# A change to a kernel

A Trainium2 kernel in raw Bass. Each change is traced through the code before it is run; then its result is given, and at the end why.

## The inputs

From the reference program:

~~~python
D_MODEL = 1024
BATCH = 1
SEQ = 512
DEPTH = 2
HEAD_DIM = 64
N_GROUP_HEADS = 4
GROUP_WIDTH = N_GROUP_HEADS * HEAD_DIM
MIX_WIDTH = 4 * GROUP_WIDTH
MLA_Q_RANK = 256
MLA_KV_RANK = 128
MLA_NOPE = 64
MLA_ROPE = 32
MLA_V = 64
SWA_KV_HEADS = 2
SWA_WINDOW = 128
IDX_HEADS = 8
IDX_DIM = 32
DSA_TOPK = 256
FOX_HEADS = 4
D_FF = 4 * D_MODEL
ROPE_THETA = 10000.0
Q_BLOCK = 128
EPS = 1e-6
IN_SPLITS = (
    MLA_Q_RANK, MLA_KV_RANK, MLA_ROPE,
    GROUP_WIDTH, SWA_KV_HEADS * HEAD_DIM, SWA_KV_HEADS * HEAD_DIM,
    GROUP_WIDTH, GROUP_WIDTH, GROUP_WIDTH, IDX_HEADS * IDX_DIM, IDX_DIM, IDX_HEADS,
    GROUP_WIDTH, GROUP_WIDTH, GROUP_WIDTH, FOX_HEADS,
)
IN_WIDTH = sum(IN_SPLITS)
DEPTH_2 = 1
HEADS_PER_GROUP = 8
ATTN_GROUPS = ((128, 1), (512, 4), (2048, 16))
N_GROUPS = len(ATTN_GROUPS)
N_ATTN_HEADS = N_GROUPS * HEADS_PER_GROUP
ATTN_WIDTH = HEADS_PER_GROUP * HEAD_DIM
QKV_WIDTH = N_GROUPS * 3 * ATTN_WIDTH
BLOCK = 128
POOL_WINDOWS = (2, 4, 8, 16)
def setup_inputs(seed=0):
    out = dict(first_inputs(seed))
    for name, value in second_inputs(seed + 1).items():
        if name != "x":
            out[name + "_2"] = value
    return out
def setup_inputs(seed=0):
    import zlib
    import numpy as np
    out = dict(_drawn_inputs(seed))
    spreads = {}
    factors = {'mla_q_norm': 8.0,
     'mla_kv_norm': 6.039,
     'swa_sinks': 8.0,
     'fox_b_f': 2.867,
     'norm_g_2': 3.683,
     'b_ada_2': 8.0,
     'pool_scale_2': 3.308}
    for name, (base, spread) in spreads.items():
        noise = np.random.default_rng([zlib.crc32(name.encode()), seed]).standard_normal(out[name].shape)
        drawn = base * np.exp(spread * noise) if base else spread * noise
        out[name] = __import__('jax').numpy.asarray(drawn.astype(out[name].dtype))
    for name, factor in factors.items():
        out[name] = (out[name] * factor).astype(out[name].dtype)
    return out
~~~

## The kernel

This version passes the check below. Parts that the changes do not touch are left out, as marked.

~~~python
from contextlib import ExitStack
import itertools
import math
import numpy as np
import concourse.bass as bass
from concourse import mybir
F32 = mybir.dt.float32
F32R = mybir.dt.float32r
BF16 = mybir.dt.bfloat16
ALU = mybir.AluOpType
ACT = mybir.ActivationFunctionType
AX = mybir.AxisListType
P = 128
D_MODEL = 1024
SEQ = 512
DEPTH = 2
TT = SEQ // P
# ... lines 18 to 39 left out
HALF_K = KT // 2
RAW_SLOTS = 4
SPLIT_SLOTS = 2
JOB_IDX, JOB_A, JOB_B, JOB_C, JOB_D, JOB_V = range(6)
# ... lines 44 to 46 left out
FFN_JOB = OUT_JOB + 2
FFN_GROUPS = 4
UP_JOBS = 2
# ... lines 50 to 53 left out
NP = len(PRODUCTS)
P_A11, P_A12, P_S2, P_S1, P_S3, P_S4, P_A22 = range(NP)
# ... lines 56 to 60 left out
def ffn_pieces():
    order = [("U", 0, n) for n in range(4)]
    for g in range(FFN_GROUPS):
        more = g + 1 < FFN_GROUPS
# ... lines 65 to 105 left out
QK_NO, PT_NO, TAKER = number_turns()
# ... lines 107 to 130 left out
    at = {}
# ... lines 132 to 166 left out
    half = dim // 2
# ... lines 168 to 174 left out
    before = np.where(j > i, 0.0, NEG)
# ... lines 176 to 263 left out
        at = dict(zip(ROLES, (MORE_RAW, s[0], s[1], s[2], s[3])))
# ... lines 265 to 267 left out
        at = roles[-1]
# ... lines 269 to 289 left out
    counts, at = [0] * (RAW_SLOTS + 1), {}
    def add(key, slot, parts=1):
        counts[slot] += 16 * parts
        at[key] = counts[slot]
# ... lines 294 to 318 left out
        self.nc, self.at = nc, at
    def place(self, name, shape, dt=F32):
# ... lines 321 to 324 left out
        self.at = -(-self.at // LINE) * LINE
def build(nc, A, out):
    ctx = ExitStack()
    with ctx:
# ... lines 329 to 357 left out
        X = base.place("X", [P, TT, D_MODEL])
# ... lines 359 to 446 left out
        xn2 = room.place("xn2", [P, TT, D_MODEL])
# ... lines 448 to 461 left out
        def again(at, name, dt=F32, shape=(P, 4, SEQ)):
# ... lines 463 to 478 left out
        var2, root2, rstd2, newton2 = (room.place(n, [P, 2, TT]) for n in ("var2", "root2", "rstd2", "newton2"))
# ... lines 480 to 484 left out
        S = ctx.enter_context(nc.psum_tensor("S", [P, 4, 512], F32))
# ... lines 486 to 526 left out
        mod_filled, mod_taken, scaled_ready = sem("mod_filled"), sem("mod_taken"), sem("scaled_ready")
        half_squared, xn2_ready = sem("half_squared"), sem("xn2_ready")
# ... lines 529 to 541 left out
        def blocks_upto(a, l, g):
            return (l * FFN_GROUPS + g) * (1 if a in WHOLE else 2)
# ... lines 544 to 546 left out
        def wait_source(eng, l, piece, hh):
# ... lines 548 to 550 left out
            elif PRODUCTS[n][1][0] == "T":
                eng.wait_ge(sum_made[PRODUCTS[n][1]], 2 * (l * FFN_GROUPS + g) + hh + 1)
# ... lines 553 to 563 left out
        def wait_taken(eng, l, g, p, r=1):
            eng.wait_ge(sum_taken, 2 * product_no(l, g, p) + r + 1)
        def wait_raw_free(sp, l, slot_c):
            g = FFN_GROUPS - 1
            if slot_c == 1:
                wait_product_split(sp, l, g, P_S2)
                sp.wait_ge(sum_made["T1"], 2 * (l * FFN_GROUPS + g) + 2)
                sp.wait_ge(sum_made["T4"], 2 * (l * FFN_GROUPS + g) + 2)
            else:
                wait_product_split(sp, l, g, (P_S1, None, P_S3, P_A22)[slot_c])
# ... lines 574 to 601 left out
        def second_loads(sp):
            for job in range(OUT2 + 2):
                for half in range(2):
                    c = 2 * job + half
                    if c < RAW_SLOTS:
                        wait_raw_free(sp, DEPTH - 1, c)
                    else:
                        sp.wait_ge(low_ready, PIECE0 + c + 1)
# ... lines 610 to 616 stand in the diff
                    sp.dma_start(bias_near[:], skewed(0, B2_H, 0, 2 * P)).then_inc(bias_loaded, 16)
                    sp.wait_ge(mod_filled, 2)
                    sp.dma_start(pool_w, A["pool_w_2"][0].rearrange("g c e -> c g e")).then_inc(pool_w_loaded, 16)
                    sp.wait_ge(x_scaled, 1)
# ... lines 621 to 627 left out
            for t in range(TT):
                for half, ready in enumerate((left_ready, out_ready)):
                    at = slice(512 * half, 512 * half + 512)
                    sp.wait_ge(ready, t + 1)
                    sp.dma_start(out[0, P * t:P * t + P, at], X[:, t, at]).then_inc(out_saved, 16)
# ... lines 633 to 646 left out
            return v.rearrange("p (n w) -> p n w", w=P if g else 2 * P)
        SCALED_ORDER = [(0, 1), (1, 1), (2, 0), (3, 0), (0, 0), (1, 0), (2, 1), (3, 1)]
        def second_squares(act, first, end):
            for no, (t, half) in enumerate(SCALED_ORDER):
# ... lines 651 to 659 stand in the diff
                                   accum_out=halves[:, half, n, t:t + 1]).then_inc(half_squared, 1)
        def second_scalar(act, last_piece):
            def ahead(job, half):
                c = 2 * (job + 1) + half
                s = raw_slot(DEPTH, c)
                if job + 1 < OUT2 + 1:
                    act.wait_ge(raw_loaded[s], LOADED[DEPTH, c])
# ... lines 667 to 672 left out
                else:
                    act.wait_ge(half_used, DEPTH * LAYER_JOBS + job + 1 - (2 if job >= OUT2 else 0))
                act.activation(w_hi[:, c % SPLIT_SLOTS], raw[:, s], ACT.Copy).then_inc(high_ready, 1)
            second_squares(act, 6, 8)
            act.wait_ge(var_ready, DEPTH + 1)
# ... lines 678 to 687 left out
            def exponentials2(g, i):
# ... lines 689 to 691 left out
                for e in range(2):
                    part = own(g, by_tile(g, prob2[:, it % 2, e, :]), blocks)
                    for n in range(tiles):
                        h = 2 * (tile0 + n) + e
                        ins = act.activation(part[:, n, :], part[:, n, :], ACT.Exp,
# ... lines 697 to 705 left out
            def merge_exponentials(no):
                act.wait_ge(combine_max, no)
                act.activation(part_a[:], part_a[:], ACT.Exp)
                act.activation(part_b[:], part_b[:], ACT.Exp).then_inc(combine_exp, 1)
            def side2():
                for g in B2_GROUPS:
                    for before, now in host_order(g):
                        if before is not None:
                            take_odd(g, before)
                        if now is not None:
                            exponentials2(g, now)
                        yield
                        if before is not None:
# ... lines 719 to 759 left out
            def left_half(t):
                act.wait_ge(tail_rooted, t + 1)
                act.activation(X[:, t, 0:512], left_rows[:, t, :], ACT.Copy, scale=rstd[:, t:t + 1]).then_inc(left_ready, 1)
            for j in range(2):
                at = slice(512 * j, 512 * j + 512)
                for t in range(TT):
                    act.wait_ge(x_added, TT * j + t + 1)
                    act.activation(xn2[:, t, at], X[:, t, at], ACT.Square, scale=D_MODEL ** -0.5,
                                   accum_out=halves[:, j, 0, t:t + 1]).then_inc(half_squared, 1)
                    if j:
                        if t:
                            left_half(t - 1)
                        act.wait_ge(var_ready, DEPTH + 1 + t + 1)
                        act.activation(std[:, t:t + 1], var[:, t:t + 1], ACT.Sqrt).then_inc(std_ready, 1)
            left_half(TT - 1)
        def second_vector(dve, step, root, normal_rows):
# ... lines 776 to 779 left out
            def scaled_row(t):
                dve.wait_ge(std_ready, DEPTH + 1 + t + 1)
# ... lines 782 to 787 left out
                dve.scalar_tensor_tensor(X[:, t, 512:D_MODEL], X[:, t, 512:D_MODEL], r, gain_row[:, 512:D_MODEL],
                                         ALU.mult, ALU.mult).then_inc(out_ready, 1)
            def gate_weights():
                for half in range(2):
                    c = 2 * (OUT2 + 1) + half
                    s = raw_slot(DEPTH, c)
                    dve.wait_ge(raw_loaded[s], LOADED[DEPTH, c])
# ... lines 795 to 797 left out
            total = newton2[:]
            step.done(dve.tensor_tensor(total, halves[:, 0], halves[:, 1], ALU.add))
            dve.tensor_scalar(var2[:, 1, :], total[:, 1, :], 1.0 / D_MODEL, EPS, ALU.mult, ALU.add)
            step.done(dve.tensor_scalar(var2[:, 0, :], total[:, 0, :], 1.0 / D_MODEL, None, ALU.mult))
            step.done(dve.scalar_tensor_tensor(var2[:, 0, :], var2[:, 1, :], EPS, var2[:, 0, :], ALU.mult, ALU.add))
# ... lines 803 to 810 stand in the diff
                        at = slice(512 * n, 512 * n + 512)
                        ins = dve.tensor_tensor(gate_row[:, at], G[:, 2 + n, :], gate_row[:, at], ALU.add)
                    ins.then_inc(mod_taken, 1)
                if t == 0:
                    dve.wait_ge(mod_filled, 1)
                    step.done(dve.tensor_tensor(mod[:], G[:, 1, 0:2 * KT], mod_b[:], ALU.add))
# ... lines 817 to 822 stand in the diff
                                  ALU.subtract).then_inc(tr_drained, 1)
            def row_maxima(g, i):
                it = item_base(g) + i
                _, m, tile0, tiles, blocks = ITEMS2[g][i]
# ... lines 827 to 836 left out
                for e in range(2):
                    heads = slice(2 * tile0 + e, 2 * (tile0 + tiles) + e - 1, 2)
                    ins = dve.tensor_reduce(head_max[:, g, m, heads], own(g, by_tile(g, prob2[:, it % 2, e, :]), blocks),
                                            AX.X, ALU.max)
# ... lines 841 to 850 left out
            def take_output(g, i):
# ... lines 852 to 855 left out
                rows = sum_b if g == 2 else sum_a
                dve.tensor_copy(rows[:, m, 2 * HD * tile0:2 * HD * tile0 + n], S[:, 2 * (it % 2), 0:n]).then_inc(o_drained, 1)
# ... lines 858 to 860 left out
            def combine(no, m_a, d_a, m_b, d_b, last):
# ... lines 862 to 864 left out
                dve.wait_ge(combine_exp, no)
# ... lines 866 to 875 left out
                for rows, part in ((sum_a, part_a), (sum_b, part_b)):
                    for t in range(TT):
                        ins = dve.tensor_tensor(heads_of(rows[:, t, ov]), heads_of(rows[:, t, ov]),
                                                part[:, t, :].unsqueeze(2).broadcast_to([P, B2_H, HD]), ALU.mult)
# ... lines 880 to 883 left out
            for t in range(TT):
                ins = dve.scalar_tensor_tensor(X[:, t, :], X[:, t, :], rstd2[:, 1, t:t + 1], gain_row[:], ALU.mult, ALU.mult)
            ins.then_inc(x_scaled, 1)
            dve.wait_ge(bias_loaded, 3 * 16)
            for gn, g in enumerate(B2_GROUPS):
                for before, now in host_order(g):
                    if before is not None:
                        take_even(g, before)
                    if now is not None:
                        row_maxima(g, now)
                    if before is not None:
# ... lines 895 to 917 left out
            for g, w in enumerate(POOL_WINDOWS):
# ... lines 919 to 957 left out
            for j in range(2):
                at = slice(512 * j, 512 * j + 512)
                for t in range(TT):
                    dve.wait_ge(bank_filled, unit2(OUT2 + j) + t + 1)
                    if not j:
# ... lines 963 to 965 left out
                        dve.tensor_tensor(X[:, t, at], X[:, t, at], tmp, ALU.add).then_inc(x_added, 1)
                        dve.wait_ge(x_added, t + 1)
                        dve.tensor_tensor(left_rows[:, t, :], X[:, t, at], gain_row[:, at], ALU.mult)
                        continue
                    dve.tensor_tensor(X[:, t, at], X[:, t, at], G[:, t, :], ALU.add).then_inc(x_added, 1)
# ... lines 971 to 978 left out
        def second_tensor(pe, three, product, in_rows, in_columns, turn):
# ... lines 980 to 993 left out
            for t in range(TT):
                pe.wait_ge(xn2_ready, t + 1)
                for k in range(HALF_K):
                    ins = pe.transpose(S[:, k, P * t:P * t + P], xn2[:, t, P * k:P * k + P], ident)
                    if t == TT - 1:
                        ins.then_inc(tr_filled, 1)
            pe.wait_ge(mod_taken, 1)
            def column_ready(k):
                pe.wait_ge(tr_drained, TR2_NORM + k + 1 + PAIR_CREDIT)
# ... lines 1003 to 1008 stand in the diff
                _, m, tile0, tiles, blocks = ITEMS2[g][i]
                if it >= 2:
                    pe.wait_ge(o_drained, OV0 + it - 1 + PAIR_CREDIT)
                q = slice(P * m, P * m + P)
# ... lines 1013 to 1020 left out
            def give_probs(g, i):
# ... lines 1022 to 1024 left out
                for e, filled in enumerate((even2_filled, odd2_filled)):
# ... lines 1026 to 1046 left out
            def side2():
                for gn, g in enumerate(B2_GROUPS):
                    all_drained(QKV + 3 * gn + 3)
                    for before, now in host_order(g):
                        if before is not None:
                            give_probs(g, before)
                        if now is not None:
                            give_scores(g, now)
                        yield
                        if before is not None:
# ... lines 1057 to 1064 left out
            for gn, g in enumerate(B2_GROUPS):
                for s in range(3):
                    job = QKV + 3 * gn + s
                    rows = every_fourth(h_hi, h_lo) if g else in_rows(h_hi, h_lo)
                    product(unit2(job), piece2(job), rows if s == 2 else in_columns(h_hi, h_lo),
# ... lines 1070 to 1094 left out
            for e in range(2):
                for half, (hi, lo) in enumerate(((at_hi, at_lo), (pt_hi, pt_lo))):
# ... lines 1097 to 1141 left out
        def _(sp):
            def cols(w, l, half, c0, c1, k0=0):
                rows = slice((k0 + half * HALF_K) * P, (k0 + (half + 1) * HALF_K) * P)
                return w[bass.ds(l, 1), rows, c0:c1].rearrange("l (k p) n -> p (l k) n", p=P)
# ... lines 1146 to 1149 left out
            for l in range(DEPTH):
                number = l * LAYER_PIECES
                for c in range(FIRST_GROUP_PIECE):
# ... lines 1153 to 1167 left out
                    if c == 0 and l == 0:
                        for t in range(TT):
                            sp.dma_start(X[:, t, :], A["x"][0, P * t:P * t + P, :]).then_inc(x_loaded[t], 16)
# ... lines 1171 to 1211 left out
                def load_down(g, role):
                    rows = D_MODEL * g + 512 * (role in ("B21", "B22"))
                    n0 = 512 * (role in ("B11", "B21"))
                    slot = role_slot(l, g, role)
                    sp.dma_start(raw_at(slot), A["w_down"][l, rows:rows + 512, n0:n0 + 512].rearrange("(k p) n -> p k n", p=P)
                                 ).then_inc(raw_loaded[slot], 16)
                def load_modulation(count):
                    if l < DEPTH - 1:
# ... lines 1220 to 1240 left out
                for g in range(1, FFN_GROUPS):
                    sums = 2 * (l * FFN_GROUPS + g)
# ... lines 1243 to 1245 left out
                    wait_product_split(sp, l, g - 1, P_S3)
# ... lines 1247 to 1250 left out
                    wait_product_split(sp, l, g - 1, P_S4)
# ... lines 1252 to 1259 left out
                    wait_product_split(sp, l, g - 1, P_A22)
# ... lines 1261 to 1265 left out
                if l == DEPTH - 1:
# ... lines 1267 to 1270 left out
        def _(pool):
            pool.sem_inc(low_ready, RAW_SLOTS)
            def split_low(l, number, c, n=512):
                pool.wait_ge(high_ready, number + 1)
                for k in range(0, HALF_K, 2):
                    part = slice(k, k + 2)
                    ins = pool.tensor_tensor(w_lo[:, c % SPLIT_SLOTS, part, 0:n], raw[:, raw_slot(l, c), part, 0:n],
                                             w_hi[:, c % SPLIT_SLOTS, part, 0:n].bitcast(F32), ALU.subtract)
# ... lines 1279 to 1285 left out
            def scale_probs(i, done):
                pool.wait_ge(inv_ready, done + (NB + i + 1))
                part = prob[:, i % 2, :, 0:P * len(key_tiles(i))]
                inverse = inv_sum[:, i % 4, :].unsqueeze(2).broadcast_to([P, 2, part.shape[2]])
                pool.tensor_tensor(part, part, inverse, ALU.mult).then_inc(prob_scaled, 1)
            for l in range(DEPTH):
# ... lines 1292 to 1300 left out
                def up_low(g, n):
                    f = FFN_AT["U", g, n]
                    for hh in range(2):
                        part = slice(2 * hh, 2 * hh + 2)
                        pool.wait_ge(ffn_high, l * LAYER_HALVES + 2 * f + hh + 1)
                        pool.tensor_tensor(w_lo[:, f % SPLIT_SLOTS, part], raw_at(up_slot(l, g, n))[:, part],
                                           w_hi[:, f % SPLIT_SLOTS, part].bitcast(F32), ALU.subtract).then_inc(ups_low, 1)
                def weights_sum(g, name, minuend, place, t2_half):
                    for hh in range(2):
                        part = slice(2 * hh, 2 * hh + 2)
                        pool.wait_ge(sum_made["T2"], t2_half + hh + 1)
                        pool.tensor_tensor(raw_at(place)[:, part], raw_at(minuend)[:, part],
                                           raw_at(role_slot(l, g, "T2"))[:, part], ALU.subtract).then_inc(sum_made[name], 1)
                for g in range(FFN_GROUPS):
                    t2_half = 2 * (l * FFN_GROUPS + g)
# ... lines 1316 to 1320 left out
                        weights_sum(g, "T1", role_slot(l, g, "B22"), role_slot(l, g, "B11"), t2_half)
                    if g + 1 < FFN_GROUPS:
                        up_low(g + 1, 0)
                    if g + 1 < FFN_GROUPS:
                        wait_product_split(pool, l, g, P_S1)
# ... lines 1326 to 1331 stand in the diff
        @block.scalar
        def _(act):
            def split_high(l, c, jobs_before, n=512):
                s = raw_slot(l, c)
                act.wait_ge(raw_loaded[s], LOADED[l, c])
                if l and c < 2:
                    wait_summed(act, l - 1, FFN_GROUPS - 1, (P_S4, P_A22)[c])
# ... lines 1339 to 1343 left out
            def square_sum(t, first=0, end=D_MODEL, to=sumsq):
                return act.activation(junk[:, t, first:end], X[:, t, first:end], ACT.Square, accum_out=to[:, t:t + 1])
# ... lines 1346 to 1348 left out
            def high_T(gain, tr, first=0, end=KT):
                for k in range(first, end):
                    act.wait_ge(tr_filled, tr + (k + 1))
                    scale = 1.0 if gain is None else gain[:, k:k + 1]
# ... lines 1353 to 1361 left out
            for l in range(DEPTH):
# ... lines 1363 to 1365 left out
                def ahead(job, half):
                    if job == OUT_JOB + 1:
                        weight_high(half)
                        return
                    split_high(l, 2 * (job + 1) + half, jobs + (job + 1), A_W if job == JOB_IDX else 512)
                def weight_half(f, hh):
                    part = slice(2 * hh, 2 * hh + 2)
# ... lines 1373 to 1388 left out
                    act.activation(w_hi[:, f % SPLIT_SLOTS, part], piece_source(l, FFN_ORDER[f])[:, part], ACT.Copy
                                   ).then_inc(ffn_high, 1)
                def weight_high(f):
                    for hh in range(2):
                        weight_half(f, hh)
                def rows_out(job, t, parts):
# ... lines 1395 to 1397 left out
                    if job == JOB_A:
                        for n, (at, width) in enumerate(((0, 256), (256, 128))):
# ... lines 1400 to 1406 left out
                def rows_parts(job, t):
# ... lines 1408 to 1410 left out
                    rows = {JOB_IDX: rows_idx, JOB_B: rows_b, JOB_A: rows_a, JOB_V: rows_v, JOB_C: rows_c}[job]
                    return [(rows[:, t, :], G[:, t, 0:PROJ_N[job]])]
# ... lines 1413 to 1502 left out
                else:
                    high_T(gain1, tr + TR_NORM1, 0, HALF_K)
                    last_piece()
                    wait_taken(act, l - 1, FFN_GROUPS - 1, P_A22)
# ... lines 1507 to 1525 left out
                def take_qk(p, units_now):
                    for n in units_now:
                        m, (what, _, at), no = head_width(p), qk_places(p)[n], QK_NO[p, n]
                        if TAKER[no]:
                            act.wait_ge(turn_filled, turns + (no + 1))
                            act.activation(qkT[0:m, p % 2, at, :], G[0:m, turn_bank(no), :], ACT.Copy,
# ... lines 1532 to 1545 left out
                def part_high(part):
# ... lines 1547 to 1549 left out
                    ins = act.activation(w_hi[:, c % SPLIT_SLOTS, part], raw[:, raw_slot(l, c), part], ACT.Copy)
                    if part.stop == HALF_K:
# ... lines 1552 to 1589 left out
                def up_tile(g, j, t):
                    no = TT * (FFN_JOB + UP_JOBS * g + j) + t + 1
                    act.wait_ge(bank_filled, unit + no)
                    tile = hidden[:, 2 * j:2 * j + 2, t, :]
                    act.activation(tile, G[:, t, :].rearrange("p (h n) -> p h n", h=2), ACT.Relu).then_inc(bank_drained, 1)
                    act.wait_ge(bank_drained, unit + no + UNITS_CREDIT)
                    act.activation(tile, tile, ACT.Square).then_inc(squared, 1)
                def block_high(g, a, hh=None):
                    part = slice(0, HALF_K) if hh is None else slice(2 * hh, 2 * hh + 2)
                    if a[0] == "S":
                        act.wait_ge(sum_made[a], blocks_upto(a, l, g) + (hh or 0) + 1)
                    else:
                        tiles = TT * (2 * (l * FFN_GROUPS + g) + (a != "A11"))
                        act.wait_ge(squared, tiles + (HALF_K if hh is None else 2 * hh + 2))
                    if a == "S4":
                        wait_summed(act, l, g, P_A11)
                    if a == "A11" and g:
                        wait_summed(act, l, g - 1, P_S4)
                    act.activation(high_of[a][:, part], sum_of[a][:, part], ACT.Copy).then_inc(act_high[a], 1)
                def products_high(g):
                    at = lambda p: FFN_AT["P", g, p]
                    more, last = g + 1 < FFN_GROUPS, l == DEPTH - 1
                    up_tile(g, 1, 3)
                    weight_half(at(P_A12), 0)
                    block_high(g, "A12", 1)
                    block_high(g, "S2", 1)
                    weight_half(at(P_A12), 1)
                    weight_high(at(P_S2))
                    block_high(g, "S1")
                    weight_high(at(P_S1))
                    block_high(g, "A22")
                    weight_half(at(P_S3), 0)
                    block_high(g, "S4")
                    weight_half(at(P_S3), 1)
                    if more:
                        up = lambda n: FFN_AT["U", g + 1, n]
                        weight_high(up(0))
                        weight_high(at(P_S4))
                        weight_high(up(1))
                        weight_high(at(P_A22))
                        for t in range(3):
                            up_tile(g + 1, 0, t)
                        weight_high(up(2))
                        up_tile(g + 1, 0, 3)
                        first_blocks_high(g + 1)
# ... lines 1635 to 1643 stand in the diff
                    else:
                        wait_taken(act, l, g, P_S3)
                        for t in (2, 3):
# ... lines 1647 to 1655 stand in the diff
                            left_square(t)
                def left_square(t):
                    act.activation(junk_left[:, t, :], X[:, t, 0:512], ACT.Square, accum_out=sumsq_left[:, t:t + 1])
                def first_blocks_high(g):
# ... lines 1660 to 1662 left out
                def second_blocks_high(g):
                    weight_high(FFN_AT["P", g, P_A11])
# ... lines 1665 to 1669 left out
                weight_high(FFN_AT["U", 0, 2])
                for t in range(TT):
                    up_tile(0, 0, t)
                weight_high(FFN_AT["U", 0, 3])
                first_blocks_high(0)
                second_blocks_high(0)
                for g in range(FFN_GROUPS):
                    products_high(g)
                def last_piece(l=l):
                    split_high(l + 1, 1, 0, 512 if l == DEPTH - 1 else IDX_W)
            second_scalar(act, last_piece)
        @block.vector
        def _(dve):
# ... lines 1683 to 1702 left out
            def normal_rows(norm_no, root_no, rows):
                inverse_norms(norm_no, root_no)
                for t in range(TT):
                    ins = dve.tensor_scalar(rows[:, t, :], X[:, t, :], rstd[:, t:t + 1], None, ALU.mult)
                return ins
            def low_T(gain, hi_no, first=0, end=KT):
                for k in range(first, end):
                    dve.wait_ge(hi_ready, hi_no + (k + 1))
                    scale = 1.0 if gain is None else gain[:, k:k + 1]
                    dve.scalar_tensor_tensor(h_lo[:, k, :], S[:, k % 4, :], scale, h_hi[:, k, :].bitcast(F32),
                                             ALU.mult, ALU.subtract).then_inc(tr_drained, 1)
            def rotate(rows, table, heads, half, first=0, end=TT):
                shape = [P, end - first, heads, half]
                x1, x2 = rows[:, first:end, :, 0:half], rows[:, first:end, :, half:2 * half]
# ... lines 1717 to 1727 left out
            for l in range(DEPTH):
# ... lines 1729 to 1754 left out
                def top_rounds(count=None):
                    if count is None:
# ... lines 1757 to 1813 left out
                def window_maxima(n):
# ... lines 1815 to 1817 left out
                    step.done(dve.tensor_reduce(neg_max[:, half, :], S[:, 2 * half:2 * half + 2, 0:width], AX.X, ALU.max,
# ... lines 1819 to 1878 left out
                for n in range(IDX_PRODUCTS):
# ... lines 1880 to 1883 left out
                    part = S[:, n % 4, 0:P * (qt + 1)]
                    if h == 0:
                        dve.tensor_scalar(acc, part, w, None, ALU.mult).then_inc(idx_drained, 1)
                    else:
                        dve.wait_ge(idx_drained, l * IDX_PRODUCTS + (n + IDX_CREDIT))
                        dve.scalar_tensor_tensor(acc, part, w, acc, ALU.mult, ALU.add).then_inc(idx_drained, 1)
# ... lines 1890 to 1910 left out
                def take_qk(p, units_now):
                    for n in units_now:
                        m, (what, _, at), no = head_width(p), qk_places(p)[n], QK_NO[p, n]
                        if not TAKER[no]:
                            dve.wait_ge(turn_filled, turns + (no + 1))
                            dve.tensor_scalar(qkT[0:m, p % 2, at, :], G[0:m, turn_bank(no), :], score_scale(p) if what == "q" else 1.0,
                                              None, ALU.mult).then_inc(even_drained, 1)
                def row_maxima(i):
                    width, half = P * len(key_tiles(i)), i % 2
                    dve.wait_ge(score_filled, score0 + (i + 1))
                    dve.tensor_reduce(neg_max[:, half, :], S[:, 2 * half:2 * half + 2, 0:width], AX.X, ALU.max,
# ... lines 1922 to 1963 left out
                def add_to_x(first_unit, col, scale=None, tiles=range(TT)):
                    for t in tiles:
                        dve.wait_ge(bank_filled, first_unit + (t + 1))
                        dst = X[:, t, 512 * col:512 * col + 512]
                        factor = 1.0 if scale is None else scale[:, t:t + 1]
# ... lines 1969 to 1976 left out
                last = l == DEPTH - 1
# ... lines 1978 to 1986 left out
                def squares_ready(g, j, hh):
                    dve.wait_ge(squared, TT * (2 * (l * FFN_GROUPS + g) + j) + 2 * hh + 2)
                def wait_made(name, g, hh):
                    dve.wait_ge(sum_made[name], blocks_upto(name, l, g) + hh + 1)
                def block_sum(g, name, first, second, op, hh):
                    part = slice(0, HALF_K) if hh is None else slice(2 * hh, 2 * hh + 2)
                    return dve.tensor_tensor(sum_of[name][:, part], sum_of[first][:, part], sum_of[second][:, part], op)
# ... lines 1994 to 2003 left out
                def sum_s4(g):
# ... lines 2005 to 2007 left out
                    dve.wait_ge(sum_made["S4"], l * FFN_GROUPS + g + 1)
                def block_low(g, a, hh=None):
                    part = slice(0, HALF_K) if hh is None else slice(2 * hh, 2 * hh + 2)
                    dve.wait_ge(act_high[a], blocks_upto(a, l, g) + (hh or 0) + 1)
                    dve.tensor_tensor(low_of[a][:, part], sum_of[a][:, part], high_of[a][:, part].bitcast(F32), ALU.subtract
                                      ).then_inc(act_low[a], 1)
                def weight_low(g, p, hh):
                    f = FFN_AT["P", g, p]
                    part = slice(2 * hh, 2 * hh + 2)
                    dve.wait_ge(ffn_high, l * LAYER_HALVES + 2 * f + hh + 1)
                    dve.tensor_tensor(w_lo[:, f % SPLIT_SLOTS, part], raw_at(product_slot(l, g, p))[:, part],
                                      w_hi[:, f % SPLIT_SLOTS, part].bitcast(F32), ALU.subtract).then_inc(downs_low, 1)
                def sum_t3(g):
# ... lines 2021 to 2023 left out
                    for hh in range(2):
                        part = slice(2 * hh, 2 * hh + 2)
                        dve.tensor_tensor(to[:, part], other[:, part], to[:, part], ALU.subtract).then_inc(sum_made["T3"], 1)
                def sum_t2(g):
# ... lines 2028 to 2030 left out
                    for hh in range(2):
                        part = slice(2 * hh, 2 * hh + 2)
                        dve.wait_ge(sum_made["T3"], 2 * (l * FFN_GROUPS + g) + hh + 1)
                        dve.tensor_tensor(to[:, part], a[:, part], b[:, part], ALU.add).then_inc(sum_made["T2"], 1)
                def take_sum(g, p, r):
                    tokens, half, before = GOES_TO[p]
                    wait_summed(dve, l, g, p, r)
                    if before is not None:
                        wait_taken(dve, l, g, before, r)
# ... lines 2040 to 2053 stand in the diff
                def sum_of_weights(g, name, role, minuend):
                    for hh in range(2):
                        part = slice(2 * hh, 2 * hh + 2)
                        dve.wait_ge(sum_made["T2"], 2 * (l * FFN_GROUPS + g) + hh + 1)
                        dve.tensor_tensor(raw_at(role_slot(l, g, role))[:, part], raw_at(role_slot(l, g, minuend))[:, part],
                                          raw_at(role_slot(l, g, "T2"))[:, part], ALU.subtract).then_inc(sum_made[name], 1)
# ... lines 2060 to 2062 left out
                def sum_t4(g):
                    wait_product_split(dve, l, g, P_A12)
                    sum_of_weights(g, "T4", "B21", "B21")
                def before_products(g):
                    weight_low(g, P_A11, 0)
                    weight_low(g, P_A11, 1)
                    sums_s1_s2(g, 0)
                    block_low(g, "A12", 0)
                def group(g):
                    more = g + 1 < FFN_GROUPS
                    sums_s1_s2(g, 1)
                    weight_low(g, P_A12, 0)
                    block_low(g, "A12", 1)
                    weight_low(g, P_A12, 1)
# ... lines 2077 to 2079 left out
                    weight_low(g, P_S2, 0)
                    take_sum(g, P_A11, 0)
                    weight_low(g, P_S2, 1)
                    take_sum(g, P_A11, 1)
                    block_low(g, "S1")
                    weight_low(g, P_S1, 0)
                    take_sum(g, P_A12, 0)
                    weight_low(g, P_S1, 1)
                    take_sum(g, P_A12, 1)
                    take_sum(g, P_S2, 0)
                    take_sum(g, P_S2, 1)
                    weight_low(g, P_S3, 0)
# ... lines 2092 to 2105 stand in the diff
                    if more:
                        add_modulation(2)
# ... lines 2108 to 2116 stand in the diff
                        sum_t3(g + 1)
# ... lines 2118 to 2126 stand in the diff
                        before_products(g + 1)
                def first_blocks_low(g):
                    for a in ("A11", "S3"):
                        for hh in range(2):
# ... lines 2131 to 2144 left out
                for g in range(FFN_GROUPS):
# ... lines 2146 to 2149 left out
        def _(pe):
            def three(dst, a_hi, a_lo, b_hi, b_lo, first, last, more=False):
                pe.matmul(dst, a_hi, b_hi, start=first, stop=False, skip_group_check=more)
                pe.matmul(dst, a_hi, b_lo, start=False, stop=False, skip_group_check=more)
                return pe.matmul(dst, a_lo, b_hi, start=False, stop=last, skip_group_check=more)
            def product(unit, number, operands, n=512, inputs_ready=None, between=None, hosted=None, tile_ready=None):
                for half in range(2):
# ... lines 2157 to 2161 left out
                    for pos, (t, kk) in enumerate(order):
# ... lines 2163 to 2191 left out
            def x_columns(k, t):
                return X[:, t, P * k:P * k + P]
# ... lines 2194 to 2212 left out
            for l in range(DEPTH):
# ... lines 2214 to 2299 left out
                def give_more(n):
                    kind = SIDE[n][0]
                    if kind == "P":
                        pe.wait_ge(score_drained, l * LAYER_SC + (SCORE[n] + 1 + PAIR_CREDIT))
                        for e, filled in enumerate((side_even, side_odd)):
# ... lines 2305 to 2309 left out
                    rows, at = (rows_a, 2 * P) if kind == "L" else (rows_b, P)
                    turn_columns(bank(n, 0), lambda t: rows[:, t, at:at + P]).then_inc(side_even, 1)
# ... lines 2312 to 2325 left out
                def window_output(n):
# ... lines 2327 to 2329 left out
                    for e in range(2):
                        for b, kb in enumerate(tiles):
# ... lines 2332 to 2335 left out
                if l == 0:
                    pe.wait_ge(tr_drained, tr + TR_NORM1 + PAIR_CREDIT)
                    for t in range(TT):
                        pe.wait_ge(x_loaded[t], 16)
                        for k in range(HALF_K):
                            ins = pe.transpose(S[:, k, P * t:P * t + P], X[:, t, P * k:P * k + P], ident)
# ... lines 2342 to 2344 left out
                else:
                    for k in range(HALF_K):
                        wait_taken(pe, l - 1, FFN_GROUPS - 1, P_S4 if k < 2 else P_A22, 1 if k < 2 else k - 2)
                        turn_rows(tr + TR_NORM1, x_columns, k, k + 1)
                product(unit + TT * JOB_IDX, number + 2 * JOB_IDX, in_rows(h_hi, h_lo, IDX_W), IDX_W,
                        tile_ready=lambda k: pe.wait_ge(tr_drained, tr + (TR_NORM1 + k + 1 + PAIR_CREDIT)),
                        hosted=half_turned(tr + TR_NORM1, lambda: wait_taken(pe, l - 1, FFN_GROUPS - 1, P_A22) if l else None))
# ... lines 2352 to 2363 left out
                def unit_taken(no):
                    who = TAKER[no]
                    pe.wait_ge(odd_drained if who else even_drained,
                               l * taken_by(who, LAYER_TURNS) + taken_by(who, no) + PAIR_CREDIT)
                def units_taken(no):
                    pe.wait_ge(even_drained, l * taken_by(0, LAYER_TURNS) + taken_by(0, no) + PAIR_CREDIT)
                    pe.wait_ge(odd_drained, l * taken_by(1, LAYER_TURNS) + taken_by(1, no) + PAIR_CREDIT)
                def give_qk(p, units_now):
                    for n in units_now:
                        (what, e, _), no = qk_places(p)[n], QK_NO[p, n]
                        if no >= 4:
                            unit_taken(bank_before(no))
                        elif no:
                            pe.wait_ge(bank_drained, unit + (TT * (PROJ_JOBS - 1) + no + 1 + UNITS_CREDIT))
                        for t in range(TT):
                            src = head_rows(p, what, e, t)
                            ins = pe.transpose(G[0:src.shape[1], turn_bank(no), P * t:P * t + P], src, ident)
# ... lines 2381 to 2403 left out
                def give_probs(i):
                    pe.wait_ge(prob_scaled, item0 + (i + 1))
                    for e in range(2):
                        no = PT_NO[i, e]
# ... lines 2408 to 2523 left out
~~~

## The check

Each version is built for the chip and then run in the instruction-level simulator with its race detector on. The run must end, and the outputs must be finite and agree with the reference within bounds. A version can fail by a data race, a semaphore race, a deadlock, NaN or inf, wrong values, a read of memory that it has not written, or a refusal by the build. The simulator fills memory that was never written with NaN and refuses most reads of bytes that still belong to an earlier tile.

## Change 1, to the kernel above

~~~diff
--- before.py
+++ after.py
@@ -610,7 +610,7 @@
                     s = raw_slot(DEPTH, c)
                     sp.dma_start(raw[:, s], weights2(job, half)).then_inc(raw_loaded[s], 16)
                 if job == QKV + 1:
-                    sp.wait_ge(xn2_ready, TT)
+                    sp.wait_ge(xn2_ready, 2 * TT)
                     sp.wait_ge(skew_saved, 16)
                     for g in (1, 2):
                         sp.dma_start(bias_far[:, g - 1], skewed(g * B2_H, B2_H, P, P)).then_inc(bias_loaded, 16)
@@ -651,9 +651,11 @@
                 if not first <= no < end:
                     continue
                 at = slice(512 * half, 512 * half + 512)
-                act.wait_ge(scaled_ready, no + 1)
-                for n, rows in enumerate((xn2, X)):
-                    k = 2 * no + n
+                wait_taken(act, DEPTH - 1, FFN_GROUPS - 1, (P_A12, P_S3, P_S4, P_A22)[no // 2], no % 2)
+                for place, (n, rows) in enumerate(((1, X), (0, xn2))):
+                    k = 2 * no + place
+                    if rows is xn2:
+                        act.wait_ge(scaled_ready, no + 1)
                     if k >= 2:
                         act.wait_ge(half_squared, k - 1)
                     act.activation(relu[:, n, :], rows[:, t, at], ACT.Square,
@@ -803,8 +805,11 @@
             dve.engine_nop().then_inc(var_ready, 1)
             dve.wait_ge(std_ready, DEPTH + 1)
             root(var2[:], root2[:], rstd2[:], newton2[:])
+            def normal_half(t, half):
+                part = xn2[:, t, 512 * half:512 * half + 512]
+                dve.tensor_scalar(part, part, rstd2[:, 0, t:t + 1], None, ALU.mult).then_inc(xn2_ready, 1)
             for t in range(TT):
-                dve.tensor_scalar(xn2[:, t, :], xn2[:, t, :], rstd2[:, 0, t:t + 1], None, ALU.mult).then_inc(xn2_ready, 1)
+                normal_half(t, 0)
                 if t == TT - 1:
                     dve.wait_ge(mod_filled, 2)
                     for n in range(2):
@@ -817,6 +822,9 @@
                     dve.scalar_tensor_tensor(mod[:, KT:2 * KT], mod[:, KT:2 * KT], 1.0, norm_col[:], ALU.add,
                                              ALU.mult).then_inc(mod_ready, 1)
             for k in range(KT):
+                if k == 2:
+                    for t in range(TT):
+                        normal_half(t, 1)
                 dve.wait_ge(full_ready, k + 1)
                 step.done(dve.tensor_copy(h_hi[:, k, :], h_full[:, k % 2, :]))
                 dve.tensor_tensor(h_lo[:, k, :], h_full[:, k % 2, :], h_hi[:, k, :].bitcast(F32),
@@ -1003,6 +1011,8 @@
             def second_half_turned(pos):
                 if pos < TT * HALF_K and pos % TT == TT - 1:
                     k = HALF_K + pos // TT
+                    if k == HALF_K:
+                        pe.wait_ge(xn2_ready, 2 * TT)
                     turn(S[:, k % 4, :], lambda t: xn2[:, t, P * k:P * k + P])
             def give_scores(g, i):
                 it = item_base(g) + i
@@ -1326,6 +1336,7 @@
                         weights_sum(g, "T4", role_slot(l, g, "B21"), role_slot(l, g, "B21"), t2_half)
                         for n in range(1, 4):
                             up_low(g + 1, n)
+            pool.wait_ge(scaled_ready, 2 * TT)
             with pool.Fori(0, (TOTAL_PIECES - PIECE0) // RAW_SLOTS) as i:
                 for c in range(RAW_SLOTS):
                     split_low(DEPTH, i * RAW_SLOTS + (PIECE0 + c), c)
@@ -1635,9 +1646,9 @@
                         weight_high(up(3))
                         second_blocks_high(g + 1)
                         return
+                    weight_high(at(P_S4))
                     if last:
                         second_squares(act, 0, 2)
-                    weight_high(at(P_S4))
                     weight_high(at(P_A22))
                     if last:
                         second_squares(act, 2, 4)
@@ -1647,9 +1658,9 @@
                             left_square(t)
                     split_high(l + 1, 0, 0, 512 if last else IDX_W)
                     if last:
+                        second_squares(act, 4, 6)
                         act.activation(std[:], inv_square[:], ACT.Sqrt).then_inc(tables_warm, 1)
                         act.wait_ge(tables_warm, 2)
-                        second_squares(act, 4, 6)
                     else:
                         wait_taken(act, l, g, P_S4)
                         for t in (0, 1):
@@ -2040,14 +2051,14 @@
                     t, at = 2 * tokens + r, slice(512 * half, 512 * half + 512)
                     dve.scalar_tensor_tensor(X[:, t, at], S[:, 2 * LONG_BANK[p] + r, :], inv_square[:, t:t + 1], X[:, t, at],
                                              ALU.mult, ALU.add).then_inc(sum_taken, 1)
-                def scale_rows(g, p):
+                def scale_rows(g, p, rows=range(2)):
                     if not last or g < FFN_GROUPS - 1:
                         return
                     tokens, half, _ = GOES_TO[p]
                     if p == P_A12:
                         dve.wait_ge(b2_loaded, 6 * 16)
                     at = slice(512 * half, 512 * half + 512)
-                    for r in range(2):
+                    for r in rows:
                         wait_taken(dve, l, g, p, r)
                         t = 2 * tokens + r
                         dve.tensor_tensor(xn2[:, t, at], X[:, t, at], gain_row[:, at], ALU.mult).then_inc(scaled_ready, 1)
@@ -2092,14 +2103,18 @@
                     weight_low(g, P_S3, 1)
                     if not more:
                         sum_t4(g)
-                        scale_rows(g, P_A12)
                     block_low(g, "S4")
+                    if not more:
+                        weight_low(g, P_S4, 0)
                     block_low(g, "A22")
                     if more:
                         add_modulation(1)
+                    else:
+                        scale_rows(g, P_A12)
                     take_sum(g, P_S1, 0)
                     take_sum(g, P_S1, 1)
-                    weight_low(g, P_S4, 0)
+                    if more:
+                        weight_low(g, P_S4, 0)
                     take_sum(g, P_S3, 0)
                     take_sum(g, P_S3, 1)
                     weight_low(g, P_S4, 1)
@@ -2108,9 +2123,9 @@
                     weight_low(g, P_A22, 0)
                     weight_low(g, P_A22, 1)
                     scale_rows(g, P_S3)
-                    take_sum(g, P_S4, 0)
-                    take_sum(g, P_S4, 1)
-                    scale_rows(g, P_S4)
+                    for r in range(2):
+                        take_sum(g, P_S4, r)
+                        scale_rows(g, P_S4, (r,))
                     if more:
                         add_modulation(1)
                         sum_s3(g + 1, 0)
@@ -2118,9 +2133,9 @@
                         sum_s3(g + 1, 1)
                         add_modulation(1)
                         first_blocks_low(g + 1)
-                    take_sum(g, P_A22, 0)
-                    take_sum(g, P_A22, 1)
-                    scale_rows(g, P_A22)
+                    for r in range(2):
+                        take_sum(g, P_A22, r)
+                        scale_rows(g, P_A22, (r,))
                     if more:
                         sum_t2(g + 1)
                         add_modulation(1)
~~~

### Trace

1. Hunks in order.
 - `second_loads`: SP waits `xn2_ready` at `2 * TT` = 8, formerly 4.
 - `second_squares`: ACT waits `sum_taken` through `wait_taken`, squares X first, then waits `scaled_ready` and squares xn2; touches `relu`, `halves`, `half_squared`.
 - `second_vector`: `normal_half` scales xn2 by halves of 512 columns; half 0 in the old place, half 1 at `k == 2`.
 - `second_half_turned`: PE waits `xn2_ready` 8 at k = 4.
 - Pool: waits `scaled_ready` 8 before the second set of splits.
 - ACT `products_high`: `weight_high(at(P_S4))` before `second_squares(act, 0, 2)`; `second_squares(act, 4, 6)` before the Sqrt.
 - `scale_rows` takes `rows`.
 - DVE `group`: in the last group `weight_low(g, P_S4, 0)` moves ahead of `block_low(g, "A22")`, and A12's scaling goes behind it; S4 and A22 alternate take and scale for each r.

2. Count of `xn2_ready`. The first loop gives 1, 2, 3, 4 for t = 0..3 on half 0; the loop at k = 2 gives 5..8 on half 1. All increments come from DVE instructions, and the Trainium skill gives DVE a strict FIFO queue. The first PE loop waits `xn2_ready, t + 1` and reads `xn2[:, t, P * k:P * k + P]` for k = 0..3, columns 0 to 511. That is exactly half 0 of tile t. The second transposes read k = 4..7, columns 512 to 1023, and the new wait at k = 4 asks for 8. The hook runs at pos = 3 with k = 4 + 0, then pos 7, 11, 15; one wait at the first covers all four.

3. Can the PE wait at pos 3 stop the engine that feeds it? DVE reaches `if k == 2` after k = 0 and k = 1, which need `full_ready` 1 and 2. Those come from S columns that PE has filled in its first loop, all four before any product. Those transposes need only `xn2_ready` 4. The `mod` writes by DVE precede the k loop too. The product's first column waits for `tr_drained` of k = 0, which DVE gives before k = 2. No edge runs back from PE's pos 3.

4. SP at `job == QKV + 1` now stalls until 8. The wait follows `sp.dma_start(raw[:, s], ...)` for that job's two halves, so the weights of jobs up to QKV + 1 are issued. DVE's k = 0 and k = 1 need the modulation jobs, which lie before QKV, and nothing loaded behind this wait. `bias_far` is read after `dve.wait_ge(bias_loaded, 3 * 16)`, beyond the k loop. The wait is only stricter than before.

5. In-place scaling of half 1: who else touches xn2 between? ACT reads xn2 in `second_squares`, and `std_ready` at `DEPTH + 1`, for which DVE waits, follows `act.wait_ge(var_ready, DEPTH + 1)`, which follows all the squares. `rstd2` is written once by `root(...)`, before both halves. `tensor_scalar` with a [P, 1] fp32 scalar on SBUF is the same operand form as before.

6. `second_squares` by hand. no = 0: `P_A12`, r = 0, place 0 uses n = 1 (X), k = 0; place 1 uses n = 0 (xn2), k = 1. no = 1: k = 2 waits `half_squared` 1, the write of `relu[:, 1]` at k = 0; k = 3 waits 2, the write of `relu[:, 0]`. no = 7: k = 14 waits 13, k = 15 waits 14. The parity is swapped consistently, and the total stays 16. Each `halves[:, half, n, t]` is still written once.

7. Is X final at the wait? `SCALED_ORDER` gives (0,1),(1,1) for A12, (2,0),(3,0) for S3, (0,0),(1,0) for S4, (2,1),(3,1) for A22. `scale_rows` waits on the same products for the same tiles. One difference matters: previously ACT was released only after S2 was taken, and now A12 alone releases it on this semaphore. Does S2 add into tokens 0, half 1? `GOES_TO` is left out. The weight names give A11·B11 and A12·B21 as the top-left block in the B11 columns, `n0 = 512`, which is half 1; in that seven-product scheme the block is the sum of those two only. `scale_rows` naming A12 agrees. `sum_taken` rises by two for each product in the take order A11, A12, S2, S1, S3, S4, A22, equal to the index order, so the threshold names the right take. X is not written again before `X * rstd2`, after the norm. No fault shows.

8. ACT against DVE in the last group. DVE: `sum_t4`, `block_low S4`, `weight_low(P_S4, 0)`, `block_low A22`, scale A12, take S1. ACT: block S4, second half of S3, `weight_high(P_S4)`, squares 0 and 1, `weight_high(P_A22)`. The DVE read of S4's high half needs ACT's `weight_high(P_S4)`, which now precedes the squares; with the old ACT order, squares waiting for scaling behind that DVE wait would have closed a cycle. ACT needs B22, which SP loads earlier, and a freed split slot. With two slots that is S1's, and PE's S1 needs only S1 splits and takes already passed on DVE. So both proceed.

9. `weight_low(P_S4, 0)` writes `w_lo` earlier in program order. Its wait on `ffn_high` follows ACT's own slot wait; those lines are left out but unchanged. In layer 0's last group the same move holds, and `scale_rows` returns at once.

10. Squares 4 and 5 sit behind `split_high(l + 1, 0, ...)`, which waits for S4 summed. They then need DVE's take and scale of S4, for which DVE needs `weight_low A22`; ACT's `weight_high(P_A22)` is earlier. The Sqrt writes `std` from `inv_square`, touching neither `relu` nor `halves`. No cycle.

11. Pool's wait: increments of `scaled_ready` are 4 products × 2 rows = 8, equal to `2 * TT`. Does reaching 8 need Pool's later splits? Scaling needs A22 summed, whose low weights are made by DVE, and `b2_loaded`, loaded by SP. Its six DMAs are in lines left out; behind `low_ready` waits of the second pieces they would now deadlock. The visible part of the `second_loads` loop shows none before the bias block, and DVE needs them before any norm, so nothing printed shows that cycle.

12. Per-row scaling writes `xn2[:, 0, 0:512]` after S4's r = 0 but before r = 1 is summed, so PE may still read S4's operands; likewise A22 and `xn2[:, 2, 512:]`. If xn2 lay over those blocks this would be a race. `room.place("xn2", ...)` is visible, the origin of `room` is not. A12's and S3's scaling already writes other parts of this tile while S4 and A22 operands are live, which suggests separate space without proving it. This stays the main risk, with `relu`'s place.

13. Weighing: counts agree, each new wait has earlier producers, and the split xn2 halves are covered by `pe.wait_ge(xn2_ready, 2 * TT)`, the line that closes the riskiest printed access. The remaining doubt is overlap of xn2 with late operands, a data race if present. The forecast is a pass.

Verdict before the run: it passes the check (chance of passing: 81 in 100).

### Result

The version passed the check.

## Why change 1 passed

A near version deadlocked:

~~~text
DeadlockException: Deadlock detected!
simulate(): machine quiescent with 9 timeline(s) still parked — deadlock:
  Core 0: DVE waits for ACT, ACT waits for DVE.
  The program has branches, so an instruction said to be still to come may never run.
  Core 0: DVE is stuck at I-6223 (TensorTensor, kernel.py:2029): ffn_high (Sem159) is 172 and must be >= 173. ACT I-3122 (Activation, kernel.py:1400) would add 1, but comes 6 instructions after I-3113, where ACT is stuck; 3 more instructions would add to it.
[cut]
~~~

From that version to this one:

~~~diff
--- before.py
+++ after.py
@@ -1647,7 +1647,7 @@
                         second_blocks_high(g + 1)
                         return
+                    weight_high(at(P_S4))
                     if last:
                         second_squares(act, 0, 2)
-                    weight_high(at(P_S4))
                     weight_high(at(P_A22))
                     if last:
~~~

The easiest place to break is the last group. DVE now runs `weight_low(g, P_S4, 0)` before `scale_rows(g, P_A12)`. That `weight_low` waits for `ffn_high`, which ACT raises in `weight_high(at(P_S4))`. ACT's `second_squares(act, 0, 2)` waits for `scaled_ready`, which only `scale_rows` raises. ACT must therefore give the S4 weights before the squares, and the moved `weight_high(at(P_S4))` does so.

The near version differs only in leaving that line after the squares. Its DVE stops in a TensorTensor with `ffn_high` 172, needing 173. The message counts ACT's blocked increment and 3 more. These four fit the two halves each of S4 and A22, the last pieces. The message gives no line for ACT's I-3113. By the printed order it is the wait for `scaled_ready` before the first square of xn2: only the squares stand between the S3 and S4 weights, and DVE had already taken A12.

The rule is in the code and the message: each engine's queue holds the increment that the other awaits. The kernel before the change had the squares first too. What protected it was DVE order: `scale_rows(g, P_A12)` stood before `block_low(g, "S4")`, and `weight_low(g, P_S4, 0)` came after `take_sum(g, P_S1, 1)`.

On a chip. No chip run of this version is shown, and a pass in the simulator leaves that open.

The trace in hindsight. Step 8 decided it: "with the old ACT order, squares waiting for scaling behind that DVE wait would have closed a cycle" is what the near version's run shows.

Recounted: `xn2_ready` reaches 4 + 4 = 8, `scaled_ready` 4 × 2 = 8, `half_squared` 16 from these squares.

The pass settles, in the simulator, the doubts of step 11 (where the six `b2_loaded` DMAs stand) and step 12 (xn2 over live operands). Step 12 ended on a guess about left-out placement. Step 7's use of `GOES_TO`, step 4's place of the modulation jobs and step 8's slot and B22 waits also rested on left-out lines.

To carry over. When a wait on one engine is moved ahead of the work that another engine waits for, list both queues in order. Check that the increment it needs does not stand behind a wait for that later work.
